# A change to a kernel

A Trainium2 kernel in Tile for eight cores. Each change is traced through the code before it is run; then its result is given, and at the end why.

## The inputs

From the reference program:

~~~python
D_MODEL = 1024
BATCH = 1
SEQ = 1024
DEPTH = 1
N_MIXERS = 2
EXPAND = 2
BRANCH = EXPAND * D_MODEL
EPS = 1e-6
DA_HEAD = 64
DA_HEADS = BRANCH // (2 * DA_HEAD)
DA_VDIM = 2 * DA_HEAD
Q_BLOCK = 128
S5_GROUP = 16
S5_GROUPS = BRANCH // S5_GROUP
S5_STATE = 64
S5_CHUNK = 128
DT_MIN = 1e-3
DT_MAX = 1e-1
kernel_name = "hybrid_diffattn_s5_gated"
_drawn_inputs = setup_float32
def setup_float32(seed: int = 0) -> dict:
    key = jax.random.key(0)
    ks = jax.random.split(key, 32)
    nrm = jax.random.normal
    f32 = jnp.float32
    D, E, G, P, C = D_MODEL, BRANCH, S5_GROUPS, S5_STATE, S5_GROUP
    inp = {}
    inp['x'] = nrm(ks[0], (BATCH, SEQ, D), f32)
    inp['l0_norm_g'] = 1.0 + 0.02 * nrm(ks[1], (D,), f32)
    inp['l0_w_in'] = nrm(ks[2], (D, 4 * E), f32) * D ** -0.5
    inp['l0_q_norm_g'] = 1.0 + 0.02 * nrm(ks[3], (DA_HEAD,), f32)
    inp['l0_k_norm_g'] = 1.0 + 0.02 * nrm(ks[4], (DA_HEAD,), f32)
    inp['l0_lam_q1'] = 0.1 * nrm(ks[5], (DA_HEAD,), f32)
    inp['l0_lam_k1'] = 0.1 * nrm(ks[6], (DA_HEAD,), f32)
    inp['l0_lam_q2'] = 0.1 * nrm(ks[7], (DA_HEAD,), f32)
    inp['l0_lam_k2'] = 0.1 * nrm(ks[8], (DA_HEAD,), f32)
    inp['l0_head_norm_g'] = 1.0 + 0.02 * nrm(ks[9], (DA_VDIM,), f32)
    inp['l0_w_out'] = nrm(ks[10], (E, D), f32) * E ** -0.5
    inp['l1_norm_g'] = 1.0 + 0.02 * nrm(ks[11], (D,), f32)
    inp['l1_w_in'] = nrm(ks[12], (D, 2 * E), f32) * D ** -0.5
    n = jnp.arange(P, dtype=f32)
    inp['l1_lam_re'] = -0.5 + 0.01 * nrm(ks[13], (G, P), f32)
    inp['l1_lam_im'] = jnp.pi * n[None, :] + 0.01 * nrm(ks[14], (G, P), f32)
    inp['l1_log_dt'] = jax.random.uniform(ks[15], (G,), f32, math.log(DT_MIN), math.log(DT_MAX))
    inp['l1_b_re'] = nrm(ks[16], (G, P, C), f32) * (2.0 * C) ** -0.5
    inp['l1_b_im'] = nrm(ks[17], (G, P, C), f32) * (2.0 * C) ** -0.5
    inp['l1_c_re'] = nrm(ks[18], (G, C, P), f32) * (2.0 * P) ** -0.5
    inp['l1_c_im'] = nrm(ks[19], (G, C, P), f32) * (2.0 * P) ** -0.5
    inp['l1_d'] = 1.0 + 0.1 * nrm(ks[20], (E,), f32)
    inp['l1_w_glu'] = nrm(ks[21], (E, E), f32) * E ** -0.5
    inp['l1_b_glu'] = 0.01 * nrm(ks[22], (E,), f32)
    inp['l1_w_out'] = nrm(ks[23], (E, D), f32) * E ** -0.5
    return inp
def setup_float32(seed=0):
    import zlib
    import numpy as np
    out = dict(_drawn_inputs(seed))
    spreads = {}
    factors = {'l0_norm_g': 3.065,
     'l0_q_norm_g': 5.629,
     'l0_k_norm_g': 7.119,
     'l0_lam_q1': 8.0,
     'l0_lam_k2': 3.383,
     'l0_head_norm_g': 5.855}
    for name, (base, spread) in spreads.items():
        noise = np.random.default_rng([zlib.crc32(name.encode()), seed]).standard_normal(out[name].shape)
        drawn = base * np.exp(spread * noise) if base else spread * noise
        out[name] = __import__('jax').numpy.asarray(drawn.astype(out[name].dtype))
    for name, factor in factors.items():
        out[name] = (out[name] * factor).astype(out[name].dtype)
    return out
def setup_inputs():
    return {k: jnp.asarray(v).astype(jnp.bfloat16) for k, v in setup_float32(0).items()}
~~~

## The kernel

This version passes the check below.

~~~python
import numpy as np
from concourse import mybir
import concourse.bass as bass
F32 = mybir.dt.float32
BF16 = mybir.dt.bfloat16
F16 = mybir.dt.float16
ALU = mybir.AluOpType
AF = mybir.ActivationFunctionType
AX = mybir.AxisListType
S = 1024
D = 1024
NT = 8
NEG = -1.0e30
EPS = 1e-6
PHASES = [[4, 5, 6, 7], [2, 3], [0, 1]]
def input_shard_spec():
    return {}
def kernel(tc, ins, outs):
    nc = tc.nc
    out = outs[0]
    x = ins["x"][0]
    w_in, w_out = ins["l0_w_in"], ins["l0_w_out"]
    slopes = (2.0 ** (-8.0 * np.arange(1, 17) / 16)).astype(np.float32).reshape(8, 2)
    slopes_t = nc.inline_tensor(slopes, name="slopes_tab")
    ident_t = nc.inline_tensor(np.eye(128, dtype=np.float16), name="ident_tab")
    from contextlib import ExitStack
    with ExitStack() as st:
        cst = st.enter_context(tc.sbuf_pool(name="cst", bufs=1))
        big = st.enter_context(tc.sbuf_pool(name="big", bufs=1))
        wk = st.enter_context(tc.sbuf_pool(name="wk", bufs=2))
        sm = st.enter_context(tc.sbuf_pool(name="sm", bufs=4))
        ps_proj = st.enter_context(tc.psum_pool(name="ps_proj", bufs=2))
        ps_s = st.enter_context(tc.psum_pool(name="ps_s", bufs=2))
        ps_t = st.enter_context(tc.psum_pool(name="ps_t", bufs=1))
        ps_o = st.enter_context(tc.psum_pool(name="ps_o", bufs=1))
        nc.scalar.preload_act_table_set("natural_log_exp_and_others")
        pid = nc.sync.partition_id()
        pid_a = nc.scalar.partition_id()
        pid_g = nc.gpsimd.partition_id()
        xT = big.tile([128, 8, S], BF16, name="xT")
        xt = []
        wq = [big.tile([128, 4, 512], BF16, name="wq%d" % i) for i in range(2)]
        wv = big.tile([128, 8, 512], BF16, name="wv")
        w_v = w_in[:, :].rearrange("(kt p) c -> p kt c", p=128)
        for hf in range(2):
            for j in range(2):
                nc.scalar.dma_start(out=wq[hf][:, :, j * 256:(j + 1) * 256],
                                    in_=w_v[:, hf * 4:(hf + 1) * 4, bass.ds(pid_a * 256 + 2048 * j, 256)])
        for t in range(NT):
            nc.sync.dma_start_transpose(out=xT[:, :, t * 128:(t + 1) * 128], in_=x[t * 128:(t + 1) * 128, :])
            xt.append(wk.tile([128, D], BF16, name="xt", bufs=3))
            nc.sync.dma_start(out=xt[t][:], in_=x[t * 128:(t + 1) * 128, :])
            if t == 3:
                for j in range(2):
                    nc.sync.dma_start(out=wv[:, :, j * 256:(j + 1) * 256],
                                      in_=w_v[:, :, bass.ds(pid * 256 + 2048 * (j + 2), 256)])
        g_sb = cst.tile([128, 8], BF16, name="g_sb")
        qg = cst.tile([128, 1], BF16, name="qg")
        kg = cst.tile([128, 1], BF16, name="kg")
        hg = cst.tile([128, 1], BF16, name="hg")
        lamv = cst.tile([128, 4, 64], BF16, name="lamv")
        slp = cst.tile([128, 2], F32, name="slp")
        ident = cst.tile([128, 128], F16, name="ident")
        nc.gpsimd.dma_start(out=g_sb[:], in_=ins["l0_norm_g"][:].rearrange("(kt p) -> p kt", p=128))
        nc.gpsimd.dma_start(out=ident[:], in_=ident_t[:, :])
        for m in range(2):
            nc.gpsimd.dma_start(out=qg[m * 64:(m + 1) * 64, :], in_=ins["l0_q_norm_g"][:].unsqueeze(1))
            nc.gpsimd.dma_start(out=kg[m * 64:(m + 1) * 64, :], in_=ins["l0_k_norm_g"][:].unsqueeze(1))
        nc.gpsimd.dma_start(out=slp[:], in_=slopes_t[bass.ds(pid_g, 1), :].to_broadcast([128, 2]))
        for n, nm in enumerate(("l0_lam_q1", "l0_lam_k1", "l0_lam_q2", "l0_lam_k2")):
            nc.gpsimd.dma_start(out=lamv[:, n, :], in_=ins[nm][:].unsqueeze(0).to_broadcast([128, 64]))
        nc.gpsimd.dma_start(out=hg[:], in_=ins["l0_head_norm_g"][:].unsqueeze(1))
        wo = big.tile([128, 16, D], BF16, name="wo")
        for q in range(4):
            nc.sync.dma_start(out=wo[:, q * 4:(q + 1) * 4, :],
                              in_=w_out[q * 512:(q + 1) * 512, :].rearrange("(kt p) c -> p kt c", p=128))
        xo = []
        for n, tl in enumerate(PHASES):
            nT = len(tl)
            M = 16 * nT
            ng, N = 128 // M, 8 * M
            xp = big.tile([128, N], BF16, name="xo%d" % n)
            for g in range(ng):
                for j, t in enumerate(tl):
                    nc.sync.dma_start(out=xp[g * M + j * 16:g * M + (j + 1) * 16, :],
                                      in_=x[bass.ds(pid * 16 + t * 128, 16), g * N:(g + 1) * N])
            xo.append(xp)
        ramp = wk.tile([128, 1024], F32, name="sb", bufs=4)
        nc.gpsimd.iota(ramp[:], pattern=[[1, S]], base=-896, channel_multiplier=0, allow_small_or_imprecise_dtypes=True)
        bias = cst.tile([128, 2, S], F32, name="bias")
        gk = cst.tile([128, 1], F32, name="gk")
        hg8 = cst.tile([128, 1], F32, name="hg8")
        ld = cst.tile([128, 2], F32, name="ld")
        lj = cst.tile([128, 64], F32, name="lj")
        le = cst.tile([128, 2], F32, name="le")
        nlam = cst.tile([128, 1], F32, name="nlam")
        wf = big.tile([128, 8, 512], F16, name="wf")
        wg = big.tile([128, 8, 512], F16, name="wg")
        g32 = cst.tile([128, 8], F32, name="g32")
        nc.vector.tensor_copy(out=g32[:], in_=g_sb[:])
        for kt in range(8):
            src = wq[kt // 4][:, kt % 4, :]
            if kt % 4 == 3:
                nc.scalar.mul(out=wf[:, kt, :], in_=src, mul=g32[:, kt:kt + 1])
            else:
                nc.vector.tensor_scalar_mul(out=wf[:, kt, :], in0=src, scalar1=g32[:, kt:kt + 1])
        nc.vector.tensor_mul(out=gk[:], in0=qg[:], in1=kg[:])
        nc.vector.tensor_scalar_mul(out=gk[:], in0=gk[:], scalar1=0.125)
        for h in range(2):
            nc.gpsimd.tensor_scalar(out=bias[:, h, :], in0=ramp[:], scalar1=slp[:, h:h + 1], scalar2=0.0,
                                    op0=ALU.mult, op1=ALU.add)
            nc.gpsimd.affine_select(out=bias[:, h, 896:], in_=bias[:, h, 896:], pattern=[[-1, 128]],
                                    compare_op=ALU.is_ge, fill=NEG, base=0, channel_multiplier=1)
        for kt in range(8):
            nc.gpsimd.tensor_scalar(out=wg[:, kt, :], in0=wv[:, kt, :], scalar1=g32[:, kt:kt + 1], scalar2=0.0,
                                    op0=ALU.mult, op1=ALU.add)
        QT = big.tile([128, 2, S], F16, name="QT")
        KT = big.tile([128, 2, S], F16, name="KT")
        V = big.tile([128, NT, 256], F16, name="V")
        ZR = [big.tile([128, 4, 256], F32, name="ZR%d" % i) for i in range(2)]
        rall = big.tile([128, NT], F32, name="rall")
        def project_qk(t):
            ts = slice(t * 128, (t + 1) * 128)
            qk = ps_proj.tile([128, 512], F32, name="pj")
            for kt in range(8):
                nc.tensor.matmul(qk[:], lhsT=xT[:, kt, ts], rhs=wf[:, kt, :], start=kt == 0, stop=kt == 7)
            sq = wk.tile([128, 512], F32, name="sq")
            nc.scalar.activation(sq[:], qk[:], AF.Square)
            junk = wk.tile([128, D], BF16, name="xsq", bufs=1)
            ssx = sm.tile([128, 1], F32, name="ssx")
            nc.scalar.activation(junk[:], xt[t][:], AF.Square, accum_out=ssx[:])
            cat = sm.tile([128, 9], F32, name="cat")
            em = sm.tile([128, 1], F32, name="em")
            ss8 = sm.tile([128, 8], F32, name="ss8")
            nc.vector.tensor_scalar(out=cat[:, 8:9], in0=ssx[:], scalar1=1.0 / D, scalar2=EPS, op0=ALU.mult, op1=ALU.add)
            nc.vector.tensor_scalar_mul(out=em[:], in0=cat[:, 8:9], scalar1=EPS)
            nc.vector.tensor_reduce(out=ss8[:], in_=sq[:].rearrange("p (g d) -> p g d", g=8), axis=AX.X, op=ALU.add)
            nc.vector.tensor_scalar(out=cat[:, 0:8], in0=ss8[:], scalar1=1.0 / 64, scalar2=em[:], op0=ALU.mult, op1=ALU.add)
            lnc = sm.tile([128, 9], F32, name="lnc")
            rst = sm.tile([128, 9], F32, name="rst")
            nc.scalar.activation(lnc[:], cat[:], AF.Ln)
            nc.scalar.activation(rst[:], lnc[:], AF.Exp, scale=-0.5)
            nc.gpsimd.tensor_copy(out=rall[:, t:t + 1], in_=rst[:, 8:9])
            qkn = wk.tile([128, 512], F16, name="qkn", bufs=1)
            nc.vector.tensor_tensor(out=qkn[:].rearrange("p (g d) -> p g d", g=8), in0=qk[:].rearrange("p (g d) -> p g d", g=8),
                                    in1=rst[:, 0:8].unsqueeze(2).to_broadcast([128, 8, 64]), op=ALU.mult)
            tp = ps_t.tile([128, 1024], F16, name="tp")
            for u in range(4):
                nc.tensor.transpose(tp[:, u * 128:(u + 1) * 128], qkn[:, u * 128:(u + 1) * 128], ident[:])
            nc.scalar.copy(out=QT[:, :, ts], in_=tp[:, 0:256].rearrange("p (h q) -> p h q", h=2))
            nc.vector.tensor_scalar_mul(out=KT[:, :, ts], in0=tp[:, 256:512].rearrange("p (h q) -> p h q", h=2), scalar1=gk[:])
        def project_vz(t):
            ts = slice(t * 128, (t + 1) * 128)
            vz = ps_proj.tile([128, 512], F32, name="pj")
            for kt in range(8):
                nc.tensor.matmul(vz[:], lhsT=xT[:, kt, ts], rhs=wg[:, kt, :], start=kt == 0, stop=kt == 7)
            nc.scalar.mul(out=V[:, t, :], in_=vz[:, 0:256], mul=rall[:, t:t + 1])
            nc.vector.tensor_scalar(out=ZR[t // 4][:, t % 4, :], in0=vz[:, 256:512], scalar1=rall[:, t:t + 1], scalar2=-40.0,
                                    op0=ALU.mult, op1=ALU.max)
        def gates(b):
            e1 = wk.tile([128, 4, 256], F32, name="e1", bufs=1)
            nc.scalar.activation(e1[:], ZR[b][:], AF.Exp, scale=-1.0)
            nc.scalar.activation(e1[:], e1[:], AF.Ln, bias=1.0)
            nc.scalar.activation(e1[:], e1[:], AF.Exp, scale=-1.0)
            nc.gpsimd.tensor_tensor(out=ZR[b][:], in0=ZR[b][:], in1=e1[:], op=ALU.mult)
        state = {}
        def front(i):
            kl = 128 * (i + 1)
            qs = slice(i * 128, (i + 1) * 128)
            ls = sm.tile([128, 2, 2], F32, name="ls")
            Ws = []
            for h in range(2):
                P = []
                sp = [ps_s.tile([128, 1024], F32, name="sp") for m in range(2)]
                for c0 in range(0, kl, 512):
                    c1 = min(kl, c0 + 512)
                    for m in range(2):
                        ms = slice(m * 64, (m + 1) * 64)
                        nc.tensor.matmul(sp[m][:, c0:c1], lhsT=QT[ms, h, qs], rhs=KT[ms, h, c0:c1], start=True, stop=True)
                for m in range(2):
                    sb = wk.tile([128, 1024], F32, name="sb", bufs=4)
                    nm = sm.tile([128, 1], F32, name="nm")
                    nc.vector.tensor_tensor_reduce(out=sb[:, :kl], in0=sp[m][:, :kl], in1=bias[:, h, S - kl:], scale=-1.0,
                                                   scalar=3.0e38, op0=ALU.add, op1=ALU.min, accum_out=nm[:])
                    p = wk.tile([128, 1024], F16, name="p%d" % m, bufs=3)
                    nc.scalar.activation(p[:, :kl], sb[:, :kl], AF.Exp, scale=-1.0, bias=nm[:], accum_out=ls[:, h, m:m + 1])
                    P.append(p)
                cf = sm.tile([128, 1], F32, name="cf")
                nc.vector.reciprocal(out=cf[:], in_=ls[:, h, 1:2])
                nc.vector.scalar_tensor_tensor(out=cf[:], in0=ls[:, h, 0:1], scalar=nlam[:], in1=cf[:], op0=ALU.mult, op1=ALU.mult)
                W = wk.tile([128, 1024], F16, name="W", bufs=3)
                if i <= 1:
                    nc.vector.scalar_tensor_tensor(out=W[:, :kl], in0=P[1][:, :kl], scalar=cf[:], in1=P[0][:, :kl],
                                                   op0=ALU.mult, op1=ALU.add)
                else:
                    nc.gpsimd.tensor_scalar(out=P[1][:, :kl], in0=P[1][:, :kl], scalar1=cf[:], scalar2=0.0, op0=ALU.mult, op1=ALU.add)
                    nc.gpsimd.tensor_tensor(out=W[:, :kl], in0=P[1][:, :kl], in1=P[0][:, :kl], op=ALU.add)
                Ws.append(W)
            state[i] = (ls, Ws)
        def back(i, dst):
            kl = 128 * (i + 1)
            ls, Ws = state.pop(i)
            po = ps_o.tile([128, 256], F32, name="po")
            for h in range(2):
                W = Ws[h]
                tp = ps_t.tile([128, 1024], F16, name="tp")
                for kb in range(i + 1):
                    nc.tensor.transpose(tp[:, kb * 128:(kb + 1) * 128], W[:, kb * 128:(kb + 1) * 128], ident[:])
                WT = wk.tile([128, 1024], F16, name="WT")
                if h == 0 and i % 2 == 0:
                    nc.scalar.copy(out=WT[:, :kl], in_=tp[:, :kl])
                else:
                    nc.vector.tensor_copy(out=WT[:, :kl], in_=tp[:, :kl])
                for kb in range(i + 1):
                    nc.tensor.matmul(po[:, h * 128:(h + 1) * 128], lhsT=WT[:, kb * 128:(kb + 1) * 128],
                                     rhs=V[:, kb, h * 128:(h + 1) * 128], start=kb == 0, stop=kb == i)
            so = sm.tile([128, 2], F32, name="so")
            jo = wk.tile([128, 128], F32, name="jo", bufs=1)
            for h in range(2):
                nc.scalar.activation(jo[:], po[:, h * 128:(h + 1) * 128], AF.Square, accum_out=so[:, h:h + 1])
            e2 = sm.tile([128, 2], F32, name="e2")
            nc.vector.scalar_tensor_tensor(out=e2[:], in0=ls[:, :, 0], scalar=EPS, in1=ls[:, :, 0], op0=ALU.mult, op1=ALU.mult)
            nc.vector.scalar_tensor_tensor(out=e2[:], in0=so[:], scalar=1.0 / 128, in1=e2[:], op0=ALU.mult, op1=ALU.add)
            nc.scalar.activation(e2[:], e2[:], AF.Ln)
            nc.scalar.activation(e2[:], e2[:], AF.Exp, scale=-0.5)
            for h in range(2):
                nc.vector.scalar_tensor_tensor(out=dst[:, h * 128:(h + 1) * 128], in0=po[:, h * 128:(h + 1) * 128],
                                               scalar=e2[:, h:h + 1], in1=ZR[i // 4][:, i % 4, h * 128:(h + 1) * 128],
                                               op0=ALU.mult, op1=ALU.mult)
        groups = [list(range(8))]
        ov = out[0] if len(out.shape) == 3 else out[:, :]
        def finish_phase(n, o_p):
            tl = PHASES[n]
            nT = len(tl)
            M = 16 * nT
            ng, N = 128 // M, 8 * M
            og = big.tile([M, 8, 256], F16, name="og%d" % n)
            with tc.collective(replica_groups=groups, shared_outs=[og[:]], sems=1) as cc:
                (recv,) = cc.sems
                inc = cc.remote_dma_broadcast_einops(og[:], o_p[:], remote_sem=recv, rearrange="R (S a) t c -> S (t a) R c")
                cc.wait_inc(recv, inc, acquire=[og[:]])
            oT = big.tile([128, 16, M], F16, name="oT%d" % n)
            per = min(16, 1024 // M)
            for b in range(16 // per):
                tp = ps_t.tile([128, 1024], F16, name="tp")
                for u in range(per):
                    kt = b * per + u
                    nc.tensor.transpose(tp[:, u * M:(u + 1) * M], og[:, kt // 2, (kt % 2) * 128:(kt % 2 + 1) * 128], ident[:M, :M])
                nc.vector.tensor_scalar_mul(out=oT[:, b * per:(b + 1) * per, :],
                                            in0=tp[:, :per * M].rearrange("p (u q) -> p u q", u=per), scalar1=hg8[:])
            pr = ps_proj.tile([128, 512], F32, name="pj")
            for kt in range(16):
                for g in range(ng):
                    nc.tensor.matmul(pr[g * M:(g + 1) * M, :N], lhsT=oT[:, kt, :], rhs=wo[:, kt, g * N:(g + 1) * N],
                                     start=kt == 0, stop=kt == 15)
            mine = big.tile([128, N], BF16, name="mine%d" % n)
            nc.vector.tensor_tensor(out=mine[:], in0=pr[:, :N], in1=xo[n][:], op=ALU.add)
            every = big.tile([128, ng * nT, N], BF16, name="every%d" % n)
            with tc.collective(replica_groups=groups, shared_outs=[every[:]], sems=1) as cc:
                (recv,) = cc.sems
                inc = cc.remote_dma_broadcast_einops(every[:], mine[:], remote_sem=recv, repeat="R (g a) f -> S (R a) g f",
                                                     sizes={"a": 16})
                cc.wait_inc(recv, inc, acquire=[every[:]])
            for g in range(ng):
                nc.sync.dma_start(out=ov[tl[0] * 128:(tl[0] + nT) * 128, g * N:(g + 1) * N].rearrange("(t p) f -> p t f", p=128),
                                  in_=every[:, g * nT:(g + 1) * nT, :])
        for t in range(NT):
            project_qk(t)
        nc.vector.tensor_scalar_mul(out=hg8[:], in0=hg[:], scalar1=0.8)
        for n in range(2):
            nc.vector.tensor_tensor_reduce(out=lj[:], in0=lamv[:, 2 * n, :], in1=lamv[:, 2 * n + 1, :], scale=1.0,
                                           scalar=0.0, op0=ALU.mult, op1=ALU.add, accum_out=ld[:, n:n + 1])
        nc.scalar.activation(le[:], ld[:], AF.Exp)
        nc.vector.scalar_tensor_tensor(out=nlam[:], in0=le[:, 1:2], scalar=-0.2, in1=le[:, 0:1],
                                       op0=ALU.add, op1=ALU.subtract)
        order = [t for tl in PHASES for t in reversed(tl)]
        front(order[0])
        for t in range(0, 4):
            project_vz(t)
        gates(0)
        for t in range(4, 8):
            project_vz(t)
        gates(1)
        k = 0
        for n, tl in enumerate(PHASES):
            o_p = big.tile([128, len(tl), 256], F16, name="o_p%d" % n)
            for t in reversed(tl):
                k += 1
                if k < NT:
                    front(order[k])
                back(t, o_p[:, t - tl[0], :])
            finish_phase(n, o_p)
~~~

## The check

Each version is built for the chip and then run in the instruction-level simulator with its race detector on. The run must end, and the outputs must be finite and agree with the reference within bounds. A version can fail by a data race, a semaphore race, a deadlock, NaN or inf, wrong values, a read of memory that it has not written, or a refusal by the build. The simulator fills memory that was never written with NaN and refuses most reads of bytes that still belong to an earlier tile. Tile gives a tile its slot at its first write; tiles of one tag take their slots in the order in which the code first writes them, while other ready work may be reordered; a deadlock over slots is found when the kernel is built.

## Change 1, to the kernel above

~~~diff
--- before.py
+++ after.py
@@ -33,7 +33,6 @@
         ps_s = st.enter_context(tc.psum_pool(name="ps_s", bufs=2))
         ps_t = st.enter_context(tc.psum_pool(name="ps_t", bufs=1))
         ps_o = st.enter_context(tc.psum_pool(name="ps_o", bufs=1))
-        nc.scalar.preload_act_table_set("natural_log_exp_and_others")
         pid = nc.sync.partition_id()
         pid_a = nc.scalar.partition_id()
         pid_g = nc.gpsimd.partition_id()
@@ -46,14 +45,22 @@
             for j in range(2):
                 nc.scalar.dma_start(out=wq[hf][:, :, j * 256:(j + 1) * 256],
                                     in_=w_v[:, hf * 4:(hf + 1) * 4, bass.ds(pid_a * 256 + 2048 * j, 256)])
-        for t in range(NT):
-            nc.sync.dma_start_transpose(out=xT[:, :, t * 128:(t + 1) * 128], in_=x[t * 128:(t + 1) * 128, :])
+        nc.scalar.preload_act_table_set("natural_log_exp_and_others")
+        def load_x(t):
             xt.append(wk.tile([128, D], BF16, name="xt", bufs=3))
             nc.sync.dma_start(out=xt[t][:], in_=x[t * 128:(t + 1) * 128, :])
-            if t == 3:
-                for j in range(2):
-                    nc.sync.dma_start(out=wv[:, :, j * 256:(j + 1) * 256],
-                                      in_=w_v[:, :, bass.ds(pid * 256 + 2048 * (j + 2), 256)])
+        def load_xT(t):
+            nc.sync.dma_start_transpose(out=xT[:, :, t * 128:(t + 1) * 128], in_=x[t * 128:(t + 1) * 128, :])
+        load_xT(0)
+        load_xT(1)
+        load_x(0)
+        load_x(1)
+        for t in range(2, NT):
+            load_xT(t)
+            load_x(t)
+        for j in range(2):
+            nc.sync.dma_start(out=wv[:, :, j * 256:(j + 1) * 256],
+                              in_=w_v[:, :, bass.ds(pid * 256 + 2048 * (j + 2), 256)])
         g_sb = cst.tile([128, 8], BF16, name="g_sb")
         qg = cst.tile([128, 1], BF16, name="qg")
         kg = cst.tile([128, 1], BF16, name="kg")
@@ -117,7 +124,7 @@
         QT = big.tile([128, 2, S], F16, name="QT")
         KT = big.tile([128, 2, S], F16, name="KT")
         V = big.tile([128, NT, 256], F16, name="V")
-        ZR = [big.tile([128, 4, 256], F32, name="ZR%d" % i) for i in range(2)]
+        ZR = [big.tile([128, 4, 256], F16, name="ZR%d" % i) for i in range(2)]
         rall = big.tile([128, NT], F32, name="rall")
         def project_qk(t):
             ts = slice(t * 128, (t + 1) * 128)
@@ -168,7 +175,7 @@
             kl = 128 * (i + 1)
             qs = slice(i * 128, (i + 1) * 128)
             ls = sm.tile([128, 2, 2], F32, name="ls")
-            Ws = []
+            Ws, Ps = [], []
             for h in range(2):
                 P = []
                 sp = [ps_s.tile([128, 1024], F32, name="sp") for m in range(2)]
@@ -185,15 +192,18 @@
                     p = wk.tile([128, 1024], F16, name="p%d" % m, bufs=3)
                     nc.scalar.activation(p[:, :kl], sb[:, :kl], AF.Exp, scale=-1.0, bias=nm[:], accum_out=ls[:, h, m:m + 1])
                     P.append(p)
-                cf = sm.tile([128, 1], F32, name="cf")
-                nc.vector.reciprocal(out=cf[:], in_=ls[:, h, 1:2])
-                nc.vector.scalar_tensor_tensor(out=cf[:], in0=ls[:, h, 0:1], scalar=nlam[:], in1=cf[:], op0=ALU.mult, op1=ALU.mult)
-                W = wk.tile([128, 1024], F16, name="W", bufs=3)
-                if i <= 1:
-                    nc.vector.scalar_tensor_tensor(out=W[:, :kl], in0=P[1][:, :kl], scalar=cf[:], in1=P[0][:, :kl],
+                Ps.append(P)
+            cf = sm.tile([128, 2], F32, name="cf")
+            nc.vector.reciprocal(out=cf[:], in_=ls[:, :, 1])
+            nc.vector.scalar_tensor_tensor(out=cf[:], in0=ls[:, :, 0], scalar=nlam[:], in1=cf[:], op0=ALU.mult, op1=ALU.mult)
+            for h in range(2):
+                P = Ps[h]
+                W = big.tile([128, kl], F16, name="W%d%d" % (i, h)) if i < 4 else wk.tile([128, 1024], F16, name="W", bufs=3)
+                if i == 4:
+                    nc.vector.scalar_tensor_tensor(out=W[:, :kl], in0=P[1][:, :kl], scalar=cf[:, h:h + 1], in1=P[0][:, :kl],
                                                    op0=ALU.mult, op1=ALU.add)
                 else:
-                    nc.gpsimd.tensor_scalar(out=P[1][:, :kl], in0=P[1][:, :kl], scalar1=cf[:], scalar2=0.0, op0=ALU.mult, op1=ALU.add)
+                    nc.gpsimd.tensor_scalar(out=P[1][:, :kl], in0=P[1][:, :kl], scalar1=cf[:, h:h + 1], scalar2=0.0, op0=ALU.mult, op1=ALU.add)
                     nc.gpsimd.tensor_tensor(out=W[:, :kl], in0=P[1][:, :kl], in1=P[0][:, :kl], op=ALU.add)
                 Ws.append(W)
             state[i] = (ls, Ws)
@@ -229,16 +239,23 @@
                                                op0=ALU.mult, op1=ALU.mult)
         groups = [list(range(8))]
         ov = out[0] if len(out.shape) == 3 else out[:, :]
-        def finish_phase(n, o_p):
-            tl = PHASES[n]
-            nT = len(tl)
-            M = 16 * nT
-            ng, N = 128 // M, 8 * M
-            og = big.tile([M, 8, 256], F16, name="og%d" % n)
+        dims = []
+        for tl in PHASES:
+            M = 16 * len(tl)
+            dims.append((tl, len(tl), M, 128 // M, 8 * M))
+        o_ps = [big.tile([128, d[1], 256], F16, name="o_p%d" % n) for n, d in enumerate(dims)]
+        ogs = [big.tile([d[2], 8, 256], F16, name="og%d" % n) for n, d in enumerate(dims)]
+        mines = [big.tile([128, d[4]], BF16, name="mine%d" % n) for n, d in enumerate(dims)]
+        everys = [big.tile([128, d[3] * d[1], d[4]], BF16, name="every%d" % n) for n, d in enumerate(dims)]
+        def send(n):
+            og = ogs[n]
             with tc.collective(replica_groups=groups, shared_outs=[og[:]], sems=1) as cc:
                 (recv,) = cc.sems
-                inc = cc.remote_dma_broadcast_einops(og[:], o_p[:], remote_sem=recv, rearrange="R (S a) t c -> S (t a) R c")
+                inc = cc.remote_dma_broadcast_einops(og[:], o_ps[n][:], remote_sem=recv, rearrange="R (S a) t c -> S (t a) R c")
                 cc.wait_inc(recv, inc, acquire=[og[:]])
+        def proj(n):
+            tl, nT, M, ng, N = dims[n]
+            og = ogs[n]
             oT = big.tile([128, 16, M], F16, name="oT%d" % n)
             per = min(16, 1024 // M)
             for b in range(16 // per):
@@ -253,19 +270,21 @@
                 for g in range(ng):
                     nc.tensor.matmul(pr[g * M:(g + 1) * M, :N], lhsT=oT[:, kt, :], rhs=wo[:, kt, g * N:(g + 1) * N],
                                      start=kt == 0, stop=kt == 15)
-            mine = big.tile([128, N], BF16, name="mine%d" % n)
-            nc.vector.tensor_tensor(out=mine[:], in0=pr[:, :N], in1=xo[n][:], op=ALU.add)
-            every = big.tile([128, ng * nT, N], BF16, name="every%d" % n)
+            nc.vector.tensor_tensor(out=mines[n][:], in0=pr[:, :N], in1=xo[n][:], op=ALU.add)
+        def gather(n):
+            tl, nT, M, ng, N = dims[n]
+            every = everys[n]
             with tc.collective(replica_groups=groups, shared_outs=[every[:]], sems=1) as cc:
                 (recv,) = cc.sems
-                inc = cc.remote_dma_broadcast_einops(every[:], mine[:], remote_sem=recv, repeat="R (g a) f -> S (R a) g f",
+                inc = cc.remote_dma_broadcast_einops(every[:], mines[n][:], remote_sem=recv, repeat="R (g a) f -> S (R a) g f",
                                                      sizes={"a": 16})
                 cc.wait_inc(recv, inc, acquire=[every[:]])
             for g in range(ng):
                 nc.sync.dma_start(out=ov[tl[0] * 128:(tl[0] + nT) * 128, g * N:(g + 1) * N].rearrange("(t p) f -> p t f", p=128),
                                   in_=every[:, g * nT:(g + 1) * nT, :])
-        for t in range(NT):
-            project_qk(t)
+        def bk(i):
+            n = [i in tl for tl in PHASES].index(True)
+            back(i, o_ps[n][:, i - PHASES[n][0], :])
         nc.vector.tensor_scalar_mul(out=hg8[:], in0=hg[:], scalar1=0.8)
         for n in range(2):
             nc.vector.tensor_tensor_reduce(out=lj[:], in0=lamv[:, 2 * n, :], in1=lamv[:, 2 * n + 1, :], scale=1.0,
@@ -273,20 +292,33 @@
         nc.scalar.activation(le[:], ld[:], AF.Exp)
         nc.vector.scalar_tensor_tensor(out=nlam[:], in0=le[:, 1:2], scalar=-0.2, in1=le[:, 0:1],
                                        op0=ALU.add, op1=ALU.subtract)
-        order = [t for tl in PHASES for t in reversed(tl)]
-        front(order[0])
+        for t in range(NT):
+            project_qk(t)
+            if 2 <= t < 6:
+                front(t - 2)
+        front(7)
         for t in range(0, 4):
             project_vz(t)
         gates(0)
+        front(6)
         for t in range(4, 8):
             project_vz(t)
         gates(1)
-        k = 0
-        for n, tl in enumerate(PHASES):
-            o_p = big.tile([128, len(tl), 256], F16, name="o_p%d" % n)
-            for t in reversed(tl):
-                k += 1
-                if k < NT:
-                    front(order[k])
-                back(t, o_p[:, t - tl[0], :])
-            finish_phase(n, o_p)
+        front(5)
+        bk(7)
+        front(4)
+        for t in (6, 5, 4):
+            bk(t)
+        send(0)
+        bk(3)
+        bk(2)
+        send(1)
+        proj(0)
+        bk(1)
+        bk(0)
+        send(2)
+        gather(0)
+        proj(1)
+        gather(1)
+        proj(2)
+        gather(2)
~~~

### Trace

1. The diff, hunk by hunk.
 - Activation-table preload moves behind the four `wq` DMAs on the scalar queue.
 - x loads: tiles 0 and 1 are transposed before the first `xt` loads; the `wv` loads go after t=7. Touches `xT`, `xt` (wk, 3 slots), `wv`.
 - `ZR` becomes F16, `[128, 4, 256]` twice.
 - `front`: `cf` becomes `[128, 2]`, computed after both heads; `W` comes from `big` for i < 4 under a unique name, otherwise from tag `W` (3 slots); only i == 4 combines on the vector engine.
 - `finish_phase` splits into `send`, `proj`, `gather`; `o_p`, `og`, `mine`, `every` become listed `big` tiles with one name per phase.
 - Main program: `front(0..3)` sit inside the projection loop, then `front(7)`, `front(6)`, `front(5)`, `bk(7)`, `front(4)`, `bk(6)`, `bk(5)`, `bk(4)`, `bk(3)`, `bk(2)`, `bk(1)`, `bk(0)`, with the collectives between.

2. Preload and x loads. The scalar DMAs need no activation table. `xt.append` still runs in the order 0..7, so `xt[t]` indexes match. `xt` tile 3 needs slot 0, which `project_qk(0)` frees with its Square of `xt[0]`. Could `wv`, now last, starve `wg` on gpsimd and through it `project_qk`? `wv` is a one-slot `big` tile with no wait of its own, and the Square of `xt[4]` has no data dependence on `wg`. No data or slot cycle arises from that chain, since ready work may pass it.

3. `ZR` in F16. The write is `scalar2=-40.0, ... op1=ALU.max`, so the low side is bounded at -40, while gate values on the positive side are of order tens at most, within F16. `e1` stays F32, and exp(40) fits there. The read in `back` is a mixed-dtype vector operand in SBUF beside one PSUM operand `po`, which keeps to the one-PSUM-input rule of the Trainium skill's PSUM page.

4. `cf`. `ls[:, :, 1]` is `[128, 2]` with step 2, and `cf[:, h:h + 1]` is read per head. All four elements of `ls` are written by the `accum_out` of both heads before the reciprocal. `nlam` is now computed ahead of the projection loop, from `lamv`, so it has been written before `front(0)`.

5. `p0`/`p1`, 3 slots each: a front now holds two slots per tag until `cf`. `front(0)` takes 2; `front(1)` takes the third and one freed by `front(0)`'s W for h=0. Those W tiles are `big` and free at once for i < 4. For 7, 6, 5, 4 the tag `W` has 3 slots and each front needs 2: the second W of `front(6)` needs a slot from `front(7)`, freed by `bk(7)`'s transposes of W. Does `bk(7)` depend on `front(6)`? It needs `W7`, `V`, `ZR[1]` and `ls` of 7, none from `front(6)`. In code order the held-back W of `front(6)` and of `front(5)` merely lag, and `P` of `front(5)` waits with them. `bk(7)`'s own tags `po`, `tp`, `WT` are next in their order once the projections are done. This chain resolves, provided `front(7)` itself can run.

6. Space, in bytes per partition.
 - `big`: `xT` 16384, `wq` 8192, `wv` 8192, `wo` 32768, `xo` 2048, `wf` and `wg` 16384, `QT`/`KT`/`V` 12288, `ZR` 4096, `o_p` 4096, `og` 12288, `mine` 2048, `every` 16384, `oT` 4096, the eight `W` tiles 5120, `rall` 32: 144416.
 - `wk`: `xt` 6144, `sb` 16384, `sq` 4096, `xsq` 2048, `qkn` 1024, `e1` 4096, `p0`/`p1` 12288, `W` 6144, `WT` 4096, `jo` 512: 56832.
 - `cst` with 32-byte padding: 9568. `sm`: 448 per set times 4, 1792.
 - Total 212608. The Trainium skill's SBUF page gives about 208 KiB usable, 212992. It fits by a few hundred bytes at most on this count, a thin margin. PSUM is unchanged: 2 + 4 + 1 + 1 = 8 banks.

7. `ls`. The line `ls = sm.tile([128, 2, 2], F32, name="ls")` has no `bufs`, so it takes 4 slots from `sm` (`bufs=4`). First write: `accum_out=ls[:, h, m:m + 1]` in the front. Last read: `in0=ls[:, :, 0]` for `e2` in the back of the same i. Its life therefore runs from front to back.
 - In the old order, `front(order[k])` ran one ahead of `back`, so at most two were live.
 - New order of first writes: ls0 slot 1, ls1 slot 2, ls2 slot 3, ls3 slot 4, ls7 none free.
 - Does anything free a slot before ls7? Only `bk(0)`, `bk(1)`, `bk(2)` or `bk(3)`, since no other line ends those tiles.

8. Can one of those backs be moved ahead of `front(7)`? Each back first writes `po` (`ps_o`, bufs=1) and `tp` (`ps_t`, bufs=1). Tiles of a tag are first written in code order, and for `po` that order is 7, 6, 5, 4, 3, 2, 1, 0. So `po` of 3 must follow `po` of 7. `po` of 7 is written by matmuls that read `WT`, from `tp`, from `W7`. `W7` is computed with `cf` of 7, from `ls` of 7, and the softmax weights of `front(7)` come from the very activations that write `ls` of 7.
 - The cycle: ls7 needs a slot held by ls0..ls3; their release needs the `e2` line of `back(3)` or a later one, which reads them last; by the tag order of `e2` that must follow the first write of `e2` of 7; that reads ls7.
 - Reordering of ready work cannot break it, because every link is a data dependence, a slot or the tag order. Moving the early `W` tiles to `big` removed the same hold for `W` but left `ls` with four slots.

9. Remaining places. `send` and `gather` use the same collective forms with separate destination tiles per phase. `proj(n)` reads `ogs[n]` after `send(n)`'s acquire, and `gather(n)` follows `proj(n)`, which writes `mines[n]`. `bk(i)` finds its phase with `.index(True)`, and `i - PHASES[n][0]` gives 0..3 or 0..1. No fault shows here.

10. Weighing: the slot cycle on `ls` is met on every schedule, at the fifth first write of that tag, and would be found while the kernel is built. The space total is close but fits. The forecast is a deadlock over the four `ls` slots at `front(7)`.

Verdict before the run: it deadlocks (chance of passing: 4 in 100).

### Result

The version deadlocked.

~~~text
concourse.bass_interp.DeadlockException: Deadlock detected!
Tile ls_704 (needed by I-715, InstActivation from kernel.py::193) is waiting for a slot of tag 'ls' (without tag= or offset=, a tile's tag is its name) of pool 'sm' (bufs=4); all of that tag's slots are held by ls_377, ls_450, ls_523, ls_596.
Tile sp_812 (needed by I-814, InstMatmult from kernel.py::186) is waiting for a slot of tag 'sp' (without tag= or offset=, a tile's tag is its name) of pool 'ps_s' (bufs=2); all of that tag's slots are held by sp_796, sp_797.
Tile sb_802 (needed by I-804, InstCustomDveAnt from kernel.py::190) is waiting for a slot of tag 'sb' (without tag= or offset=, a tile's tag is its name) of pool 'wk' (bufs=4); all of that tag's slots are held by sb_711, sb_716, sb_727, sb_732.
Tile nm_803 (needed by I-804, InstCustomDveAnt from kernel.py::190) is waiting for a slot of tag 'nm' (without tag= or offset=, a tile's tag is its name) of pool 'sm' (bufs=4); all of that tag's slots are held by nm_712, nm_717, nm_728, nm_733.
If the tiles on a line above must be live at the same time, raise bufs= for their tag or give some of them another tag.
Core 0, ins I-731, InstActivation from kernel.py::193 deadlocked waiting for instruction I-715, InstActivation from kernel.py::193 to start in instruction I-731
Core 0, ins I-736, InstActivation from kernel.py::193 deadlocked waiting for instruction I-720, InstActivation from kernel.py::193 to start in instruction I-736
Core 0, ins I-738, InstReciprocal from kernel.py::197 deadlocked waiting for instruction I-720, InstActivation from kernel.py::193 to complete in instruction I-738
Core 0, ins I-738, InstReciprocal from kernel.py::197 deadlocked waiting for instruction I-736, InstActivation from kernel.py::193 to complete in instruction I-738
Core 0, ins I-739, InstTensorScalarPtr from kernel.py::198 deadlocked waiting for instruction I-731, InstActivation from kernel.py::193 to complete in instruction I-739
[cut]
~~~

## Trying a fix

Steps 7 and 8 found it: ls_704 is the tile of `front(7)`, and ls_377, ls_450, ls_523 and ls_596 are those of `front(0)` to `front(3)`. Seven are live once `front(5)` is reached, so the tag needs seven slots; `bk(7)` then releases one for `front(4)`.

~~~diff
--- before.py
+++ after.py
@@ -175,5 +175,5 @@
             kl = 128 * (i + 1)
             qs = slice(i * 128, (i + 1) * 128)
-            ls = sm.tile([128, 2, 2], F32, name="ls")
+            ls = sm.tile([128, 2, 2], F32, name="ls", bufs=7)
             Ws, Ps = [], []
             for h in range(2):
~~~

With seven slots the fronts of 0 to 3, 7, 6 and 5 get their `ls` before any back. The later `W` tiles still wait on `bk(7)`, then `bk(6)`, but neither waits on them. Three padded slots add 96 bytes, bringing the traced total to 212704 of about 208 KiB. That margin of about 100 bytes, and faults in the reordered collectives that the build never reached, are the remaining risks. Chance of passing: 80 in 100.

The patched version passed the check.

The run confirms that seven `ls` slots break the cycle, though the patched version was not run on a chip. The patch cures the fault and keeps the whole change, giving up 96 bytes. The try's "so the tag needs seven slots" is too strong: by the code, five would already let `front(7)` run and `bk(7)` release its tile, with `front(6)` waiting for it. No run tested that count, or a reordering that starts a back earlier. The try's "neither waits on them" holds for `bk(7)` only: `bk(6)` needs the second `W` of `front(6)`, which waits for `bk(7)`. That is a chain and no cycle, since each back waits only on earlier ones; the second `W` of `front(4)` waits for `bk(5)` in the same way.

## Why change 1 failed

A tile takes its slot at its first write, and the first writes of one tag come in code order; both rules are in the check's text. So the scheduler cannot break a cycle that the order of `e2` closes; more slots, another tag for some of the tiles, or another order in the code can do it. In the passing kernel `front(order[k])` ran one tile ahead of its back, leaving at most two `ls` live, so four slots were ample.

On a chip. The build stops while the instructions are being ordered, so no program exists and nothing reaches a chip.

The trace in hindsight. The forecast of a deadlock was right, and steps 7 and 8 decided it. The space sum of step 6 recounts to 144416 + 56832 + 9568 + 1792 = 212608; the repair adds three padded slots of 32 bytes, 212704, still below about 212,800. The patched version keeps the `W` and `p0`/`p1` chains of step 5, the F16 `ZR` of step 3 and the tight space of step 6, and it passes with them. In step 5, "`P` of `front(5)` waits with them" goes too far: the third `W` slot lets `front(6)` combine its first head, which frees the `P` slots that `front(5)` needs for its second.

To carry over. When a change runs several producers ahead of their consumers, count for every tag whose tile lives from producer to consumer how many are live at the furthest point, and compare that with its `bufs`, the small statistics tiles included. Where the count exceeds `bufs`, ask whether the consumer that frees a slot can run first. Moving only the large tiles to their own names leaves the cycle in place.
